# Attention output staging: one buffer each for the raw output and the inverse sums, store-completion waits one block back, and more semaphores reused from the projection stage

A Trainium2 kernel in raw Bass, reviewed for correctness before it was run.

## The reference

~~~python
import jax, jax.numpy as jnp
from jax import lax
import numpy as np
D_MODEL = 1024
BATCH = 1
SEQ = 2048
DEPTH = 1
GRID_W = 64
CTX_LEN = 256
MLA_HEADS = 8
MLA_Q_RANK = 256
MLA_KV_RANK = 128
MLA_NOPE = 64
MLA_ROPE = 32
MLA_V = 64
RET_HEADS = 8
RET_DK = 64
RET_DV = 64
RET_CHUNK = 128
N_EXPERTS = 16
EC_CAPACITY = 2
D_EXPERT = 768
Q_BLOCK = 128
ROPE_BASE = 10000.0
EPS = 1e-6
MIX_WIDTH = MLA_HEADS * MLA_V + RET_HEADS * RET_DV
IN_SIZES = (MLA_Q_RANK, MLA_KV_RANK, MLA_ROPE, RET_HEADS * RET_DK, RET_HEADS * RET_DK, RET_HEADS * RET_DV, RET_HEADS * RET_DV)
IN_SPLITS = tuple(int(s) for s in np.cumsum(IN_SIZES)[:-1])
D_IN = int(sum(IN_SIZES))
kernel_name = 'hybrid_mla_retention_ec_dit'
def rmsnorm(x, g):
    xf = x.astype(jnp.float32)
    y = xf * lax.rsqrt(jnp.mean(xf * xf, axis=-1, keepdims=True) + EPS)
    return (y * g.astype(jnp.float32)).astype(x.dtype)
def rope_2d(x, row, col):
    d = x.shape[-1]
    nf = d // 4
    inv = ROPE_BASE ** (-jnp.arange(nf, dtype=jnp.float32) / nf)
    ang = jnp.concatenate([row[:, None] * inv, col[:, None] * inv], axis=-1)
    cos = jnp.cos(ang)[None, :, None, :].astype(x.dtype)
    sin = jnp.sin(ang)[None, :, None, :].astype(x.dtype)
    x1, x2 = x[..., : d // 2], x[..., d // 2:]
    return jnp.concatenate([x1 * cos - x2 * sin, x1 * sin + x2 * cos], axis=-1)
def mla_qkv(cq, ckv, kr, g_q, g_kv, w_uq, w_ukv, row, col):
    B, L, _ = cq.shape
    q = (rmsnorm(cq, g_q) @ w_uq).reshape(B, L, MLA_HEADS, MLA_NOPE + MLA_ROPE)
    kv = (rmsnorm(ckv, g_kv) @ w_ukv).reshape(B, L, MLA_HEADS, MLA_NOPE + MLA_V)
    q_nope, q_rope = q[..., :MLA_NOPE], q[..., MLA_NOPE:]
    k_nope, v = kv[..., :MLA_NOPE], kv[..., MLA_NOPE:]
    k_rope = kr[:, :, None, :]
    if row is not None:
        q_rope = rope_2d(q_rope, row, col)
        k_rope = rope_2d(k_rope, row, col)
    k_rope = jnp.broadcast_to(k_rope, (B, L, MLA_HEADS, MLA_ROPE))
    return (jnp.concatenate([q_nope, q_rope], axis=-1),
            jnp.concatenate([k_nope, k_rope], axis=-1), v)
def block_attention(q, k, v):
    B, L, H, dk = q.shape
    nb = L // Q_BLOCK
    scale = dk ** -0.5
    qb = q.reshape(B, nb, Q_BLOCK, H, dk).transpose(1, 0, 2, 3, 4)
    def one_block(qblk):
        s = jnp.einsum('bqhd,bkhd->bhqk', qblk, k).astype(jnp.float32) * scale
        p = jax.nn.softmax(s, axis=-1).astype(v.dtype)
        return jnp.einsum('bhqk,bkhd->bqhd', p, v)
    out = lax.map(one_block, qb)
    return out.transpose(1, 0, 2, 3, 4).reshape(B, L, H, v.shape[-1])
def retention_qkv(rq, rk, rv, row, col):
    B, L, _ = rq.shape
    q = rq.reshape(B, L, RET_HEADS, RET_DK)
    k = rk.reshape(B, L, RET_HEADS, RET_DK) * (RET_DK ** -0.5)
    v = rv.reshape(B, L, RET_HEADS, RET_DV)
    if row is not None:
        q = rope_2d(q, row, col)
        k = rope_2d(k, row, col)
    return q, k, v
def retention_chunks(q, k, v, log_gamma, r0, inclusive):
    B, L, H, dk = q.shape
    dv = v.shape[-1]
    C = RET_CHUNK
    nc = L // C
    dt = q.dtype
    idx = jnp.arange(C, dtype=jnp.float32)
    diff = idx[:, None] - idx[None, :]
    mask = (diff >= 0) if inclusive else (diff > 0)
    decay_in = jnp.where(mask[None], jnp.exp(log_gamma[:, None, None] * jnp.maximum(diff, 0.0)[None]), 0.0)
    xi = jnp.exp(log_gamma[None, :] * (idx[:, None] + 1.0))
    zeta = jnp.exp(log_gamma[None, :] * (C - 1.0 - idx)[:, None])
    decay_chunk = jnp.exp(log_gamma * C)[None, :, None, None]
    qc = q.reshape(B, nc, C, H, dk)
    kc = k.reshape(B, nc, C, H, dk)
    vc = v.reshape(B, nc, C, H, dv)
    s = jnp.einsum('bnihd,bnjhd->bnhij', qc, kc) * decay_in.astype(dt)
    y_inner = jnp.einsum('bnhij,bnjhe->bnihe', s, vc)
    u = jnp.einsum('bnjhd,bnjhe->bnhde', kc * zeta[:, :, None].astype(dt), vc).astype(jnp.float32)
    def step(r, u_c):
        return decay_chunk * r + u_c, r
    r_fin, r_prev = lax.scan(step, r0, u.transpose(1, 0, 2, 3, 4))
    r_prev = r_prev.transpose(1, 0, 2, 3, 4).astype(dt)
    y_cross = jnp.einsum('bnihd,bnhde->bnihe', qc * xi[:, :, None].astype(dt), r_prev)
    return (y_inner + y_cross).reshape(B, L, H, dv), r_fin
def bidirectional_retention(q, k, v, qc, kc, vc, lg_f, lg_b):
    B = q.shape[0]
    r0 = jnp.zeros((B, RET_HEADS, RET_DK, RET_DV), jnp.float32)
    flip = lambda t: t[:, ::-1]
    yc_f, rc_f = retention_chunks(qc, kc, vc, lg_f, r0, True)
    y_f, _ = retention_chunks(q, k, v, lg_f, rc_f, True)
    yc_b, rc_b = retention_chunks(flip(qc), flip(kc), flip(vc), lg_b, r0, False)
    y_b, _ = retention_chunks(flip(q), flip(k), flip(v), lg_b, rc_b, False)
    return y_f + flip(y_b), yc_f + flip(yc_b)
def retention_out(y, gate, g_ret):
    B, L, H, dv = y.shape
    yf = y.astype(jnp.float32)
    mu = jnp.mean(yf, axis=-1, keepdims=True)
    var = jnp.mean(jnp.square(yf - mu), axis=-1, keepdims=True)
    yn = ((yf - mu) * lax.rsqrt(var + EPS)).reshape(B, L, H * dv) * g_ret.astype(jnp.float32)
    return yn.astype(y.dtype) * jax.nn.silu(gate)
def hybrid_mixer(h, hc, row, col, w_in, g_q, g_kv, w_uq, w_ukv, exp_f, exp_b, g_ret, w_o, want_ctx):
    B, S, _ = h.shape
    Lc = hc.shape[1]
    cq, ckv, kr, rq, rk, rv, rg = jnp.split(h @ w_in, IN_SPLITS, axis=-1)
    cq_c, ckv_c, kr_c, rq_c, rk_c, rv_c, rg_c = jnp.split(hc @ w_in, IN_SPLITS, axis=-1)
    q_a, k_a, v_a = mla_qkv(cq, ckv, kr, g_q, g_kv, w_uq, w_ukv, row, col)
    q_ac, k_ac, v_ac = mla_qkv(cq_c, ckv_c, kr_c, g_q, g_kv, w_uq, w_ukv, None, None)
    o_att = block_attention(q_a, jnp.concatenate([k_a, k_ac], axis=1), jnp.concatenate([v_a, v_ac], axis=1))
    lg_f = jnp.log1p(-jnp.exp2(-exp_f.astype(jnp.float32)))
    lg_b = jnp.log1p(-jnp.exp2(-exp_b.astype(jnp.float32)))
    q_r, k_r, v_r = retention_qkv(rq, rk, rv, row, col)
    q_rc, k_rc, v_rc = retention_qkv(rq_c, rk_c, rv_c, None, None)
    y_r, y_rc = bidirectional_retention(q_r, k_r, v_r, q_rc, k_rc, v_rc, lg_f, lg_b)
    y_lat = jnp.concatenate([o_att.reshape(B, S, MLA_HEADS * MLA_V), retention_out(y_r, rg, g_ret)], axis=-1) @ w_o
    if not want_ctx:
        return y_lat, None
    o_att_c = block_attention(q_ac, k_ac, v_ac)
    y_ctx = jnp.concatenate([o_att_c.reshape(B, Lc, MLA_HEADS * MLA_V), retention_out(y_rc, rg_c, g_ret)], axis=-1) @ w_o
    return y_lat, y_ctx
def expert_choice_ffn(h, w_router, w_gate, w_up, w_down):
    B, L, D = h.shape
    cap = EC_CAPACITY * L // N_EXPERTS
    aff = jax.nn.softmax((h @ w_router).astype(jnp.float32), axis=-1)
    g, idx = lax.top_k(jnp.swapaxes(aff, 1, 2), cap)
    xs = jax.vmap(lambda hb, ib: hb[ib])(h, idx)
    a = jnp.einsum('becd,edf->becf', xs, w_gate)
    u = jnp.einsum('becd,edf->becf', xs, w_up)
    y = jnp.einsum('becf,efd->becd', jax.nn.silu(a) * u, w_down) * g[..., None].astype(h.dtype)
    return jax.vmap(lambda ib, yb: jnp.zeros((L, D), yb.dtype).at[ib.reshape(-1)].add(yb.reshape(-1, D)))(idx, y)
def setup_inputs(seed: int = 0) -> dict:
    key = jax.random.key(seed)
    ks = jax.random.split(key, 24)
    f32 = jnp.float32
    def nrm(k, shape, scale):
        return jax.random.normal(k, shape, f32) * scale
    def gain(k, shape):
        return 1.0 + 0.05 * jax.random.normal(k, shape, f32)
    L = DEPTH
    head_exp = 5.0 + jnp.arange(RET_HEADS, dtype=f32)
    return {
        'x': nrm(ks[0], (BATCH, SEQ, D_MODEL), 1.0),
        'c': nrm(ks[1], (BATCH, D_MODEL), 1.0),
        'ctx': nrm(ks[2], (BATCH, CTX_LEN, D_MODEL), 1.0),
        'c_ctx': nrm(ks[3], (D_MODEL,), 1.0),
        'w_ada': nrm(ks[4], (L, D_MODEL, 6 * D_MODEL), 0.5 * D_MODEL ** -0.5),
        'b_ada': nrm(ks[5], (L, 6 * D_MODEL), 0.02),
        'g_norm_mix': gain(ks[6], (L, D_MODEL)),
        'g_norm_ffn': gain(ks[7], (L, D_MODEL)),
        'w_in': nrm(ks[8], (L, D_MODEL, D_IN), D_MODEL ** -0.5),
        'g_q_lora': gain(ks[9], (L, MLA_Q_RANK)),
        'g_kv_lora': gain(ks[10], (L, MLA_KV_RANK)),
        'w_uq': nrm(ks[11], (L, MLA_Q_RANK, MLA_HEADS * (MLA_NOPE + MLA_ROPE)), MLA_Q_RANK ** -0.5),
        'w_ukv': nrm(ks[12], (L, MLA_KV_RANK, MLA_HEADS * (MLA_NOPE + MLA_V)), MLA_KV_RANK ** -0.5),
        'ret_exp_fwd': head_exp + 0.1 * jax.random.normal(ks[13], (L, RET_HEADS), f32),
        'ret_exp_bwd': head_exp + 0.1 * jax.random.normal(ks[14], (L, RET_HEADS), f32),
        'g_ret': gain(ks[15], (L, RET_HEADS * RET_DV)),
        'w_o': nrm(ks[16], (L, MIX_WIDTH, D_MODEL), MIX_WIDTH ** -0.5),
        'w_router': nrm(ks[17], (L, D_MODEL, N_EXPERTS), D_MODEL ** -0.5),
        'w_exp_gate': nrm(ks[18], (L, N_EXPERTS, D_MODEL, D_EXPERT), D_MODEL ** -0.5),
        'w_exp_up': nrm(ks[19], (L, N_EXPERTS, D_MODEL, D_EXPERT), D_MODEL ** -0.5),
        'w_exp_down': nrm(ks[20], (L, N_EXPERTS, D_EXPERT, D_MODEL), D_EXPERT ** -0.5),
        'g_final': gain(ks[21], (D_MODEL,)),
    }
def reference(x, c, ctx, c_ctx, w_ada, b_ada, g_norm_mix, g_norm_ffn, w_in, g_q_lora, g_kv_lora, w_uq, w_ukv, ret_exp_fwd, ret_exp_bwd, g_ret, w_o, w_router, w_exp_gate, w_exp_up, w_exp_down, g_final):
    S = x.shape[1]
    rows = S // GRID_W
    row = jnp.repeat(jnp.arange(rows, dtype=jnp.float32), GRID_W)
    col = jnp.tile(jnp.arange(GRID_W, dtype=jnp.float32), rows)
    for layer in range(DEPTH):
        last = layer == DEPTH - 1
        mod = jax.nn.silu(c) @ w_ada[layer] + b_ada[layer]
        sh1, sc1, ga1, sh2, sc2, ga2 = (m[:, None, :] for m in jnp.split(mod, 6, axis=-1))
        mod_c = jax.nn.silu(c_ctx) @ w_ada[layer] + b_ada[layer]
        csh1, csc1, cga1, csh2, csc2, cga2 = jnp.split(mod_c, 6)
        h = rmsnorm(x, g_norm_mix[layer]) * (1.0 + sc1) + sh1
        hc = rmsnorm(ctx, g_norm_mix[layer]) * (1.0 + csc1) + csh1
        y, yc = hybrid_mixer(h, hc, row, col, w_in[layer], g_q_lora[layer], g_kv_lora[layer], w_uq[layer], w_ukv[layer], ret_exp_fwd[layer], ret_exp_bwd[layer], g_ret[layer], w_o[layer], not last)
        x = x + ga1 * y
        h = rmsnorm(x, g_norm_ffn[layer]) * (1.0 + sc2) + sh2
        x = x + ga2 * expert_choice_ffn(h, w_router[layer], w_exp_gate[layer], w_exp_up[layer], w_exp_down[layer])
        if not last:
            ctx = ctx + cga1 * yc
            hc = rmsnorm(ctx, g_norm_ffn[layer]) * (1.0 + csc2) + csh2
            ctx = ctx + cga2 * expert_choice_ffn(hc, w_router[layer], w_exp_gate[layer], w_exp_up[layer], w_exp_down[layer])
    return rmsnorm(x, g_final)
_drawn_inputs = setup_inputs
def setup_inputs(seed=0):
    import zlib
    import numpy as np
    out = dict(_drawn_inputs(seed))
    spreads = {}
    factors = {'b_ada': 2.959,
     'g_norm_mix': 3.78,
     'g_norm_ffn': 4.962,
     'g_q_lora': 8.0,
     'g_kv_lora': 8.0,
     'w_uq': 3.123,
     'g_ret': 7.226}
    for name, (base, spread) in spreads.items():
        noise = np.random.default_rng([zlib.crc32(name.encode()), seed]).standard_normal(out[name].shape)
        drawn = base * np.exp(spread * noise) if base else spread * noise
        out[name] = __import__('jax').numpy.asarray(drawn.astype(out[name].dtype))
    for name, factor in factors.items():
        out[name] = (out[name] * factor).astype(out[name].dtype)
    return out
~~~

## The kernel before

This version failed with a semaphore race:

~~~text
SemaphoreRace: Activation (I-9589) waits for semaphore $177 att_out_stored >= 144, which can be met by SP (I-4442) (incremented it to 112), SP (I-4443) (incremented it to 128), SP (I-4446) (incremented it to 144) and also by SP (I-4449) (incremented it to 160), SP (I-4450) (incremented it to 176), SP (I-4453) (incremented it to 192): on hardware the wait may pass after either.
~~~

Parts that the change does not touch are left out, as marked.

~~~python
import concourse.bass as bass
from concourse import mybir
from contextlib import ExitStack, contextmanager
F32 = mybir.dt.float32
U32 = mybir.dt.uint32
ALU = mybir.AluOpType
ACT = mybir.ActivationFunctionType
AX = mybir.AxisListType
P = 128
D = 1024
KD = D // P
SEQ, CTX = 2048, 256
TC, TM = CTX // P, SEQ // P
T = TC + TM
TOK = T * P
H = 8
NOPE, ROPE, DV = 64, 32, 64
DQ = NOPE + ROPE
QR, KVR = 256, 128
LAT = QR + KVR + ROPE
RW = 512
IN_PARTS = (slice(0, LAT), slice(LAT, LAT + RW), slice(LAT + RW, LAT + 2 * RW))
GRID_W = 64
ROPE_BASE = 10000.0
EPS = 1e-6
E, CAP, FE = 16, 2 * SEQ // 16, 768
KF = FE // P
RK_SCALE = 64 ** -0.5
ATT_SCALE = float(DQ) ** -0.5
N_SHARED_ROWS = 48 + 8 + 8 + 2 + 1
ROW_BADA, ROW_GMIX, ROW_GFFN, ROW_GQ, ROW_GKV = 0, 48, 56, 64, 66
# ... lines 32 to 45 left out
class ParitySignal:
    def __init__(self, nc, ctx, name, n=1):
        self.n = n
        self.sems = [ctx.enter_context(nc.semaphore(f"{name}_{x}")) for x in ("even", "odd")]
    def wait(self, eng, turn, u):
        eng.wait_ge(self.sems[u], turn * (16 * self.n) + (2 - u) * 16 * self.n)
def signals(nc, ctx, stage, steps, dma=(), unprimed=()):
    return {n: Signal(ctx.enter_context(nc.semaphore(f"{stage}_{n}")), per, lead=0 if n in unprimed else 2,
# ... lines 54 to 61 left out
class Settled:
    def __init__(self, nc, ctx):
        self.sem = ctx.enter_context(nc.semaphore("waits_settled"))
    def __call__(self, eng):
        eng.sem_inc(self.sem, 1)
def split_tensor(nc, ctx, name, shape):
    F32R = mybir.dt.float32r
    parts = ctx.enter_context(nc.sbuf_tensor(name, shape, F32R))
# ... lines 70 to 75 left out
def stage_semaphores(nc):
    taken = []
    def sem(name):
        taken.append(nc.alloc_semaphore(name=name))
# ... lines 80 to 101 left out
def modulation(nc, ins, perm, weights, w_loaded, xt, rope, x_loaded, tables):
    with stage_semaphores(nc) as sem, ExitStack() as ctx:
        def sb(name, shape, dt=F32):
            return ctx.enter_context(nc.sbuf_tensor(name, shape, dt))
        NCH = 4
        CW = 2 * D // NCH
# ... lines 108 to 124 left out
        pcol = [ctx.enter_context(nc.psum_tensor(f"ada_col{j}", [P, 8], F32)) for j in range(2)]
        prow = [ctx.enter_context(nc.psum_tensor(f"ada_row{j}", [P, 512], F32)) for j in range(2)]
        psh = ctx.enter_context(nc.psum_tensor("shared_ps", [P, P], F32))
# ... lines 128 to 268 left out
def project(nc, ins, perm, scratch, weights, w_loaded, xt, rope, x_loaded, tables, sg, settled):
    with ExitStack() as ctx:
        def sb(name, shape, dt=F32):
            return ctx.enter_context(nc.sbuf_tensor(name, shape, dt))
# ... lines 273 to 283 left out
        MW = 256
        MODS = 4 * D // MW
# ... lines 286 to 303 left out
        banks = [ctx.enter_context(nc.psum_tensor(f"bank{b}", [P, 512], F32)) for b in range(8)]
        zero_state = ctx.enter_context(nc.semaphore("zero_state"))
        w_rounded = ctx.enter_context(nc.semaphore("w_in_rounded"))
        w_rest = ctx.enter_context(nc.semaphore("w_in_rest"))
# ... lines 308 to 659 left out
def retention(nc, ins, perm, scratch, sg, once, settled):
    with ExitStack() as ctx:
        def sb(name, shape, dt=F32):
            return ctx.enter_context(nc.sbuf_tensor(name, shape, dt))
# ... lines 664 to 691 left out
        banks = [ctx.enter_context(nc.psum_tensor(f"rbank{b}", [P, 512], F32)) for b in range(8)]
# ... lines 693 to 850 left out
        def _(act):
# ... lines 852 to 856 left out
            def evacuate_qx(r):
                sg["y_psum"].wait(act, r - 1)
                for g in range(2):
                    sg["chunk_T"].wait(act, r, 3 + g)
                    act.activation(qxT[:, 4 * g:4 * g + 4, :].rearrange("p h n -> p (h n)"), banks[4 + g][:, :], ACT.Copy).then_inc(sg["chunk_qxT"].sem, 1)
            def square(r):
                sg["y_centred"].wait(act, r)
                sg["y_var"].wait(act, r - 1, 1)
                act.activation(ysq[:, :], yc[:, :], ACT.Square).then_inc(sg["y_squared"].sem, 1)
            def store(r):
                sg["y_T"].wait(act, r)
                act.activation(mixT[:, :, bass.ds((TM - 1) * P - r * P, P)], banks[7][:, :].rearrange("p (a n) -> p a n", a=4), ACT.Copy).then_inc(sg["mix_stored"].sem, 1)
            def round_h(r, u):
                h_loaded.wait(act, r, u)
                sg["z_psum"].wait(act, r - 2)
                act.activation(hT[u][:, 0, :, :], hT_whole[u][:, 1, :, :], ACT.Copy).then_inc(sg["h_rounded"].sem, 1)
            def gate_exp(r):
                sg["z_psum"].wait(act, r, 2)
# ... lines 875 to 888 left out
            for part in range(2):
                act.wait_ge(perm["w_qg_loaded"][part], 16)
                for k in range(KD):
                    act.activation(w_hi[:, part, k, :], w_whole[:, part, k, :], ACT.Copy).then_inc(w_rounded.sem, 1)
            round_h(1, 1)
            gate_exp(0)
# ... lines 895 to 898 left out
        def _(dve):
# ... lines 900 to 921 left out
            def gate_rows(r):
                sg["gate_exp"].wait(dve, r)
                dve.tensor_scalar(gate[:, :], gate[:, :], 1.0, None, ALU.add).then_inc(sg["gate"].sem, 1)
                sg["gate"].wait(dve, r, 1)
                dve.reciprocal(gate[:, :], gate[:, :]).then_inc(sg["gate"].sem, 1)
                sg["gate"].wait(dve, r, 2)
                dve.tensor_tensor(gate[:, :], banks[1][:, :], gate[:, :], ALU.mult).then_inc(sg["gate"].sem, 1)
# ... lines 929 to 988 left out
RETENTION_STEPS = {
# ... lines 990 to 994 left out
RETENTION_ONCE = {"power_set": ("mod_row", 1), "first_carry": ("mod_psum", 2), "w_rounded": ("h_rounded", 16), "w_rest": ("h_rest", 16)}
RETENTION_ONCE_DMAS = {"g_ret_loaded": "q_stored", "context_loaded": "state_stored"}
def attention(nc, perm, scratch, sg, settled):
    NB, QB = SEQ // 512, 512
    HB = QB // 2
    S_BANKS = (0, 1, 2, 7)
    BLOCKS = H * NB
    G = 3
    GROUPS = T // G
    PAIRS = T // 2
    with ExitStack() as ctx:
        def sb(name, shape, dt=F32):
            return ctx.enter_context(nc.sbuf_tensor(name, shape, dt))
        kT, k_whole = zip(*[split_tensor(nc, ctx, f"head_kT{u}", [DQ, 2, TOK]) for u in range(2)])
        qT, q_whole = zip(*[split_tensor(nc, ctx, f"head_qT{u}", [DQ, 2, SEQ]) for u in range(2)])
        v1 = [sb(f"head_v{u}", [P, T, DV]) for u in range(2)]
        sc = [sb(f"scores{u}", [P, T, QB]) for u in range(2)]
        acc = [sb(f"prob_sums{u}", [P, G, QB]) for u in range(2)]
        mx = sb("score_max", [P, 2, QB])
        mq = sb("max_cols", [P, 4])
        mrep = mx[:, 1, :].rearrange("p (c n) -> p c n", c=4)
        o_sb = [sb(f"out_T{u}", [P, HB]) for u in range(2)]
        inv = [sb(f"sums_inverse{u}", [P, P]) for u in range(2)]
        ones = sb("ones_32", [P, 32])
        low = [ctx.enter_context(nc.psum_tensor(f"abank{b}", [P, 512], F32)) for b in range(3)]
        mx_psum = ctx.enter_context(nc.psum_tensor("max_bank", [P, 2, QB], F32))
        banks = [*low, mx_psum[:, 0, :], mx_psum[:, 1, :],
                 *[ctx.enter_context(nc.psum_tensor(f"abank{b}", [P, 512], F32)) for b in range(5, 8)]]
        kq_loaded, v_loaded = ParitySignal(nc, ctx, "head_kq_loaded", 3), ParitySignal(nc, ctx, "head_v_loaded")
        ones_set = ctx.enter_context(nc.semaphore("ones_set"))
        assert nc.sbuf_base <= perm["mix_at"], (nc.sbuf_base, perm["mix_at"])
        block = ctx.enter_context(nc.Block())
        def loop(eng, turn):
            for j in range(2 * NB):
                turn(0, j, j, True)
# ... lines 1030 to 1034 left out
        THIRD = TOK // 3
# ... lines 1036 to 1055 left out
        def _(sp):
            def load_kq(head, u):
                for dst, src in ((k_whole[u][0:NOPE, 1, :], scratch["kT_heads"][bass.ds(head, 1), :, :].rearrange("o d n -> (o d) n")),
                                 (k_whole[u][NOPE:DQ, 1, :], scratch["krT"]),
                                 (q_whole[u][:, 1, :], scratch["qT"][bass.ds(head, 1), :, CTX:].rearrange("o d n -> (o d) n"))):
                    sp.dma_start(dst, src).then_inc(kq_loaded.sems[u], 32)
            def load_v(head, u):
                v = scratch["v"].rearrange("(t p) (h d) -> p t h d", p=P, h=H)[:, :, bass.ds(head, 1), :].rearrange("p t o d -> p t (o d)")
                sp.dma_start(v1[u][:, :, :], v).then_inc(v_loaded.sems[u], 32)
            def store(head, n, b):
                sg["raw"].wait(sp, b)
                settled(sp)
                for half in range(2):
                    q = n * QB + half * HB
                    sp.dma_start(scratch["attT"][bass.ds(head * DV, DV), q:q + HB], o_sb[n % 2][64 * half:64 * half + 64, :]).then_inc(sg["out_stored"].sem, 16)
                sg["inverse"].wait(sp, b)
                settled(sp)
                q = scratch["att_inv"][bass.ds(head, 1), n * QB:(n + 1) * QB].rearrange("o (c n) -> (o c) n", c=4)
                sp.dma_start(q, inv[n % 2][0:P:32, :]).then_inc(sg["out_stored"].sem, 16)
            for u in range(2):
                load_kq(u, u)
                load_v(u, u)
            def turn(pair, j, b, more):
                if has_before(pair, j):
                    store(pair * 2 + ((j - 1) // NB), (j - 1) % NB, b - 1)
                if j % NB == NB - 2 and not final_pair(pair):
                    sg["s_psum"].wait(sp, b + 1)
                    settled(sp)
                    load_kq(pair * 2 + (2 + j // NB), j // NB)
                if j % NB == NB - 1 and not final_pair(pair):
                    sg["valued"].wait(sp, b)
                    settled(sp)
                    load_v(pair * 2 + (2 + j // NB), j // NB)
            loop(sp, turn)
            store(H - 1, NB - 1, BLOCKS - 1)
            sg["out_stored"].wait(sp, BLOCKS - 1)
        @block.gpsimd
        def _(pool):
            def turn(pair, j, b, more):
                p, a = sc[j % 2], acc[j % 2]
                sg["probs"].wait(pool, b, 2)
                sg["out_psum"].wait(pool, b - 2)
                pool.tensor_tensor(a[:, :, :], p[:, 0:G, :], p[:, G:2 * G, :], ALU.add).then_inc(sg["summed"].sem, 1)
                for g in range(2, GROUPS):
                    sg["probs"].wait(pool, b, g + 1)
                    sg["summed"].wait(pool, b, g - 1)
                    pool.tensor_tensor(a[:, :, :], a[:, :, :], p[:, g * G:(g + 1) * G, :], ALU.add).then_inc(sg["summed"].sem, 1)
            pool.memset(ones[:, :], 1.0).then_inc(ones_set, 1)
            loop(pool, turn)
        @block.tensor
        def _(pe):
            def score(u, qb, b, kt):
# ... lines 1108 to 1112 left out
                m.then_inc(sg["s_psum"].sem, 1)
            def head_ready(head, u):
                kq_loaded.wait(pe, head, u)
                v_loaded.wait(pe, head, u)
                sg["rounded"].wait(pe, head)
                sg["rest"].wait(pe, head)
            def max_rows(b):
                sg["max_keys"].wait(pe, b)
# ... lines 1121 to 1123 left out
            def max_spread(b):
                sg["max_rep"].wait(pe, b)
                sg["shifted"].wait(pe, b - 1)
                for c in range(4):
                    m = pe.transpose(banks[4][:, c * P:(c + 1) * P], mrep[:, c, :], perm["ident"][:, :])
                m.then_inc(sg["max_psum"].sem, 1)
            def weighted(u, j, b, g):
                ps, p = banks[5 + j % 2], sc[j % 2]
                if g == 0:
                    sg["raw"].wait(pe, b - 2)
                    sg["inverse"].wait(pe, b - 2)
                sg["probs"].wait(pe, b, g + 1)
                for kt in range(g * G, (g + 1) * G):
                    for half in range(2):
# ... lines 1138 to 1140 left out
            def prob_sum(j, b):
                ps, a = banks[5 + j % 2], acc[j % 2]
                sg["summed"].wait(pe, b)
                for t in range(G):
                    for c in range(4):
                        m = pe.matmul(ps[32 * c:32 * c + 32, HB:HB + P], ones[:, :], a[:, t, c * P:(c + 1) * P],
                                      start=False, stop=(t == G - 1), skip_group_check=True)
                m.then_inc(sg["out_psum"].sem, 1)
            def turn(pair, j, b, more):
                nxt = (j + 1) % (2 * NB)
# ... lines 1151 to 1158 left out
                for g in range(GROUPS):
# ... lines 1160 to 1164 left out
                    if not more and g == 3:
                        prob_sum((j - 1) % 2, b - 1)
                m.then_inc(sg["valued"].sem, 1)
            sg["rounded"].wait(pe, 0)
            sg["rest"].wait(pe, 0)
# ... lines 1170 to 1178 left out
        def _(act):
            def split(head, u, n):
                kq_loaded.wait(act, head, u)
                for x, whole, c in thirds(u, n):
                    act.activation(x[:, 0, c], whole[:, 1, c], ACT.Copy).then_inc(sg["rounded"].sem, 1)
            def copy_scores(j, b, g):
                sg["summed"].wait(act, b - 2, max(g, 1))
                for kt in range(g * G, (g + 1) * G):
                    sg["s_psum"].wait(act, b, kt + 1)
                    act.activation(sc[j % 2][:, kt, :], banks[S_BANKS[kt % 4]][:, :], ACT.Copy).then_inc(sg["scores"].sem, 1)
            def probabilities(j, b, g):
                x = sc[j % 2][:, g * G:(g + 1) * G, :]
                sg["shifted"].wait(act, b, g + 1)
                act.activation(x, x, ACT.Exp, scale=ATT_SCALE).then_inc(sg["probs"].sem, 1)
            def raw_output(j, b):
                sg["out_psum"].wait(act, b)
                sg["out_stored"].wait(act, b - 2)
                act.activation(o_sb[j % 2][:, :], banks[5 + j % 2][:, 0:HB], ACT.Copy).then_inc(sg["raw"].sem, 1)
            def turn(pair, j, b, more):
                probabilities(j, b, 0)
                if more:
                    sg["valued"].wait(act, b - 1)
                    for g in range(3):
                        copy_scores((j + 1) % 2, b + 1, g)
                probabilities(j, b, 1)
                if more:
                    for g in range(3, GROUPS):
                        copy_scores((j + 1) % 2, b + 1, g)
                    if has_before(pair, j):
                        raw_output((j - 1) % 2, b - 1)
# ... lines 1209 to 1221 left out
        def _(dve):
            def split(head, u, n):
                for i, (x, whole, c) in enumerate(thirds(u, n)):
                    sg["rounded"].wait(dve, head, 2 * n + i + 1)
                    dve.tensor_tensor(x[:, 1, c], whole[:, 1, c], x[:, 0, c].bitcast(F32), ALU.subtract).then_inc(sg["rest"].sem, 1)
            def maximum(j, b, n):
# ... lines 1228 to 1230 left out
                if n == 1:
                    sg["max_psum"].wait(dve, b - 1)
                    sg["shifted"].wait(dve, b - 1)
                    dve.tensor_tensor(dst[:, :, :], s[:, 0:2, :], s[:, 2:4, :], ALU.max).then_inc(sg["max_keys"].sem, 1)
                else:
# ... lines 1236 to 1239 left out
                dve.tensor_tensor(mx[:, 0, :], mx[:, 0, :], mx[:, 1, :], ALU.max).then_inc(sg["max_keys"].sem, 1)
            def spread(b):
                sg["max_T"].wait(dve, b)
                dve.tensor_reduce(mq[:, :], banks[3].rearrange("p (c n) -> p c n", c=4), axis=AX.X, op=ALU.max).then_inc(sg["max_rep"].sem, 1)
                sg["max_rep"].wait(dve, b, 1)
                dve.tensor_copy(mrep, last(mq[:, :], P)).then_inc(sg["max_rep"].sem, 1)
            def shift(j, b, g):
                x = sc[j % 2][:, g * G:(g + 1) * G, :]
                sg["max_psum"].wait(dve, b)
                dve.tensor_tensor(x, x, mid(banks[4], G), ALU.subtract).then_inc(sg["shifted"].sem, 1)
            def inverse(j, b):
                sg["raw"].wait(dve, b)
                sg["out_stored"].wait(dve, b - 2)
                dve.reciprocal(inv[j % 2][:, :], banks[5 + j % 2][:, HB:HB + P]).then_inc(sg["inverse"].sem, 1)
            def turn(pair, j, b, more):
                for g in range(2, GROUPS):
                    shift(j, b, g)
                if more:
                    for n in range(1, PAIRS):
                        maximum((j + 1) % 2, b + 1, n)
                    fold(b + 1)
                if has_before(pair, j):
                    inverse((j - 1) % 2, b - 1)
                if more:
                    spread(b + 1)
                    split_next(split, pair, j)
                    for g in (0, 1):
                        shift((j + 1) % 2, b + 1, g)
                else:
                    inverse(j % 2, b)
            for n in range(3):
                split(0, 0, n)
            for n in range(1, PAIRS):
                maximum(0, 0, n)
            fold(0)
            spread(0)
            for g in (0, 1):
                shift(0, 0, g)
            loop(dve, turn)
ATTENTION_STEPS = {"rounded": 6, "rest": 6, "s_psum": 18, "scores": 18, "max_keys": 9, "max_T": 1, "max_rep": 2,
                   "max_psum": 1, "shifted": 6, "probs": 6, "summed": 5, "valued": 1, "out_psum": 1, "raw": 1, "inverse": 1, "out_stored": 3}
ATTENTION_DMAS = ("out_stored",)
def mix_out(nc, ins, perm, scratch, sg, w_loaded, settled):
    with ExitStack() as ctx:
        def sb(name, shape, dt=F32):
            return ctx.enter_context(nc.sbuf_tensor(name, shape, dt))
        w_o, w_o_whole = split_tensor(nc, ctx, "w_o_sb", [P, 2, KD, D])
        w_r = sb("w_router_sb", [P, KD, E])
        mt, mt_whole = zip(*[split_tensor(nc, ctx, f"mix_tile{u}", [P, 2, KD, P]) for u in range(2)])
        KH = KD // 2
        xt = [sb(f"x_again{u}", [P, D]) for u in range(2)]
        x2 = [sb(f"x2_tile{u}", [P, D]) for u in range(2)]
        xn = sb("x2_normed", [P, D])
# ... lines 1293 to 1302 left out
        banks = [ctx.enter_context(nc.psum_tensor(f"obank{b}", [P, 512], F32)) for b in range(7)]
        x_loaded, att_loaded = ParitySignal(nc, ctx, "x_again_loaded"), ParitySignal(nc, ctx, "att_tile_loaded", 3)
        r_loaded = ctx.enter_context(nc.semaphore("w_router_loaded"))
        power = sb("x2_minus_half", [P, 1])
        power_set = ctx.enter_context(nc.semaphore("x2_minus_half_set"))
        ffn_folded = ctx.enter_context(nc.semaphore("ffn_rows_folded"))
# ... lines 1309 to 1320 left out
        def _(sp):
            def load(row, u):
                sp.dma_start(xt[u][:, :], ins["x_all"][bass.ds(row, P), :]).then_inc(x_loaded.sems[u], 32)
            def load_att(token, u):
                sp.dma_start(mt_whole[u][:, 1, 0:KH, :], scratch["attT"].rearrange("(k p) n -> p k n", p=P)[:, :, bass.ds(token, P)]).then_inc(att_loaded.sems[u], 32)
                for w in range(2):
                    heads = scratch["att_inv"].rearrange("(o k w) n -> w o k n", o=1, w=2)[w, :, :, bass.ds(token, P)]
                    sp.dma_start(inv[u][64 * w:64 * w + 64, :, :], heads.to_broadcast([64, KH, P])).then_inc(att_loaded.sems[u], 32)
            load(CTX, 0)
            load_att(0, 0)
            load_att(P, 1)
            for half in range(2):
                c = slice(half * 512, (half + 1) * 512)
                for g in range(2):
                    k = slice(4 * g, 4 * g + 4)
                    sp.dma_start(w_o_whole[:, 1, k, c], ins["w_o"][0].rearrange("(k p) n -> p k n", p=P)[:, k, c]).then_inc(w_loaded[2 * half + g].sem, 16)
            load(CTX + P, 1)
            sp.dma_start(ga1[:, :], scratch["mod_rows"][:, 0:D].partition_broadcast(P)).then_inc(r_loaded, 16)
# ... lines 1339 to 1355 left out
        def _(pool):
            def mix_rest(m, u):
                x = mt[u]
                for n, whole in enumerate((mt_whole[u][:, 1, 0:KH, :], mixT[:, :, bass.ds(m * P, P)])):
                    k = slice(n * KH, (n + 1) * KH)
                    sg["mix_rounded"].wait(pool, m, n + 1)
                    settled(pool)
                    pool.tensor_tensor(x[:, 1, k, :], whole, x[:, 0, k, :].bitcast(F32), ALU.subtract).then_inc(sg["mix_rest"].sem, 1)
            def turn(m, u, behind, ahead):
                sg["x2_rstd"].wait(pool, m, 1)
                sg["x2_normed"].wait(pool, m - 1)
                settled(pool)
                pool.tensor_scalar(st[:, 1:2], st[:, 0:1], EPS, None, ALU.add).then_inc(sg["x2_rstd"].sem, 1)
                sg["x2_rstd"].wait(pool, m, 2)
                pool.tensor_tensor(st[:, 1:2], st[:, 1:2], power[:, 0:1], ALU.pow).then_inc(sg["x2_rstd"].sem, 1)
                if ahead:
                    mix_rest(m + 2, u)
# ... lines 1373 to 1378 left out
        def _(pe):
            def y_half(m, u, half, first):
                for k in range(KD):
                    if first and k % 4 == 0:
                        sg["w_o_rest"].wait(pe, 0, 2 * half + k // 4 + 1)
                    for n, (mp, wp) in enumerate(((0, 0), (0, 1), (1, 0))):
                        x = pe.matmul(banks[2 * u + half][:, :], mt[u][:, mp, k, :], w_o[:, wp, k, half * 512:(half + 1) * 512],
                                      start=(k == 0 and n == 0), stop=(k == KD - 1 and n == 2))
                x.then_inc(sg["y_psum"].sem, 1)
            def transposes(m):
                sg["x2_normed"].wait(pe, m)
                for g in range(2):
                    sg["h2T"].wait(pe, m - 1)
                    for k in range(4):
                        x = pe.transpose(banks[4 + g][:, k * P:(k + 1) * P], xn[:, (4 * g + k) * P:(4 * g + k + 1) * P], perm["ident"][:, :])
                    x.then_inc(sg["x2T_psum"].sem, 1)
            def router(m):
                sg["h2T"].wait(pe, m)
                sg["router_exp"].wait(pe, m - 1)
                pe.wait_ge(r_loaded, 64)
                for k in range(KD):
                    x = pe.matmul(banks[6][:, 0:E], h2T[:, k, :], w_r[:, k, :], start=(k == 0), stop=(k == KD - 1))
                x.then_inc(sg["r_psum"].sem, 1)
            def turn(m, u, behind, ahead):
                sg["mix_rest"].wait(pe, m)
                sg["x2"].wait(pe, m - 2)
                y_half(m, u, 0, behind == 0)
# ... lines 1406 to 1415 left out
        def _(act):
            def round_mix(m, u):
                sg["y_psum"].wait(act, m - 2)
                sg["att_scaled"].wait(act, m)
                settled(act)
                for n, whole in enumerate((mt_whole[u][:, 1, 0:KH, :], mixT[:, :, bass.ds(m * P, P)])):
                    act.activation(mt[u][:, 0, n * KH:(n + 1) * KH, :], whole, ACT.Copy).then_inc(sg["mix_rounded"].sem, 1)
            def softmax(m):
                sg["router"].wait(act, m, 1)
                act.activation(lg[:, :], banks[6][:, 0:E], ACT.Exp, bias=soft[:, 0:1], accum_out=soft[:, 1:2]).then_inc(sg["router_exp"].sem, 1)
            def turn(m, u, behind, ahead):
                sg["x2"].wait(act, m)
                sg["x2_rstd"].wait(act, m - 1)
                act.activation(junk[:, :], x2[u][:, :], ACT.Square, scale=D ** -0.5, accum_out=st[:, 0:1]).then_inc(sg["x2_rstd"].sem, 1)
                if behind == 2:
                    softmax(m - 2)
# ... lines 1432 to 1434 left out
            for n in range(4):
                act.wait_ge(w_loaded[n].sem, w_loaded[n].start + 16)
                c, k = slice(n // 2 * 512, n // 2 * 512 + 512), slice(n % 2 * 4, n % 2 * 4 + 4)
                act.activation(w_o[:, 0, k, c], w_o_whole[:, 1, k, c], ACT.Copy).then_inc(sg["w_o_rounded"].sem, 1)
            round_mix(1, 1)
            loop(act, turn)
# ... lines 1441 to 1443 left out
        def _(dve):
            def scale_att(m, u):
                att_loaded.wait(dve, m, u)
                settled(dve)
                x = mt_whole[u][:, 1, 0:KH, :]
                dve.tensor_tensor(x, x, inv[u][:, :, :], ALU.mult).then_inc(sg["att_scaled"].sem, 1)
            def router(m):
                for g in range(2):
                    sg["x2T_psum"].wait(dve, m, g + 1)
                    sg["r_psum"].wait(dve, m - 1)
                    dve.tensor_copy(h2T[:, 4 * g:4 * g + 4, :].rearrange("p k n -> p (k n)"), banks[4 + g][:, :]).then_inc(sg["h2T"].sem, 1)
            def largest(m):
                sg["r_psum"].wait(dve, m)
                dve.tensor_reduce(soft[:, 0:1], banks[6][:, 0:E], axis=AX.X, op=ALU.max, negate=True).then_inc(sg["router"].sem, 1)
            def probabilities(m):
                sg["router_exp"].wait(dve, m)
                dve.reciprocal(soft[:, 2:3], soft[:, 1:2]).then_inc(sg["router"].sem, 1)
                sg["router"].wait(dve, m, 2)
                dve.tensor_scalar(aff[:, :, bass.ds(m, 1)].rearrange("p e o -> p (e o)"), lg[:, :], soft[:, 2:3], None, ALU.mult).then_inc(sg["router"].sem, 1)
            def turn(m, u, behind, ahead):
                x_loaded.wait(dve, m, u)
                sg["x2_stored"].wait(dve, m - 2)
                sg["x2_normed"].wait(dve, m - 2)
                for half in range(2):
                    c = slice(half * 512, (half + 1) * 512)
                    sg["y_psum"].wait(dve, m, half + 1)
                    dve.tensor_tensor(x2[u][:, c], banks[2 * u + half][:, :], ga1[:, c], ALU.mult).then_inc(sg["x2"].sem, 1)
                    if half == 0 and behind == 2:
                        largest(m - 2)
                sg["x2"].wait(dve, m, 2)
                dve.tensor_tensor(x2[u][:, :], x2[u][:, :], xt[u][:, :], ALU.add).then_inc(sg["x2"].sem, 1)
                if behind:
                    router(m - 1)
                sg["x2_rstd"].wait(dve, m, 1)
                sg["xn_stored"].wait(dve, m - 1)
                sg["x2T_psum"].wait(dve, m - 1)
                sg["x2_rstd"].wait(dve, m)
                dve.scalar_tensor_tensor(xs[:, :], x2[u][:, :], st[:, 1:2], ffn_rows[:, 1, :], ALU.mult, ALU.mult).then_inc(sg["x2_scaled"].sem, 1)
                sg["x2_scaled"].wait(dve, m)
                settled(dve)
                dve.tensor_tensor(xn[:, :], xs[:, :], ffn_rows[:, 0, :], ALU.add).then_inc(sg["x2_normed"].sem, 1)
# ... lines 1485 to 1490 left out
            for n in range(4):
                sg["w_o_rounded"].wait(dve, 0, n + 1)
                c, k = slice(n // 2 * 512, n // 2 * 512 + 512), slice(n % 2 * 4, n % 2 * 4 + 4)
                dve.tensor_tensor(w_o[:, 1, k, c], w_o_whole[:, 1, k, c], w_o[:, 0, k, c].bitcast(F32), ALU.subtract).then_inc(sg["w_o_rest"].sem, 1)
            dve.wait_ge(r_loaded, 64)
            dve.scalar_tensor_tensor(ffn_rows[:, 1, :], ffn_rows[:, 1, :], 1.0, g_ffn[:, :], ALU.add, ALU.mult).then_inc(ffn_folded, 1)
            dve.wait_ge(ffn_folded, 1)
            loop(dve, turn)
            largest(TM - 2)
            probabilities(TM - 2)
            router(TM - 1)
            largest(TM - 1)
            probabilities(TM - 1)
MIX_OUT_STEPS = {"x2": 3, "x2_stored": 1, "x2_normed": 1, "xn_stored": 1, "y_psum": 2, "h2T": 2,
                 "x2T_psum": 2, "r_psum": 1, "router": 3, "router_exp": 1, "x2_rstd": 3, "att_scaled": 1}
MIX_OUT_STEPS_AGAIN = {"x2_scaled": ("x_normed", 1), "mix_rounded": ("k_rows", 2), "mix_rest": ("v_rows", 2), "w_o_rounded": ("k_zeta", 4), "w_o_rest": ("ret_v", 4)}
MIX_OUT_DMAS = ("x2_stored", "xn_stored")
def experts(nc, ins, perm, scratch, out, sg, d_loaded, settled):
    Y_BANKS = (3, 4, 5, 2)
    BITS = 30
    with ExitStack() as ctx:
        def sb(name, shape, dt=F32):
            return ctx.enter_context(nc.sbuf_tensor(name, shape, dt))
        BF16 = mybir.dt.bfloat16
        F32R = mybir.dt.float32r
        M = TM
        FG = 4
        GC = 2 * P
        NG, ND = FE // GC, 2 * KF
        RING = 6
        gu_at = nc.sbuf_base
        w_gu, w_gu_whole = zip(*[split_tensor(nc, ctx, f"w_gate_up{c}", [P, 2, 2, KD, GC]) for c in range(NG)])
        HELD = 2 * 2 * KD * GC // D
        rows_in = [nc.alloc_sbuf_tensor_at(f"final_in{c}", [P, HELD, D], F32, offset=gu_at + c * HELD * D * 4) for c in range(M // HELD)]
        w_d, w_d_whole = zip(*[split_tensor(nc, ctx, f"w_down{i}", [P, 2, 512]) for i in range(RING)])
        HALF = M // 2
        SEG = P // E
        ROUNDS = BITS // 2
# ... lines 1529 to 1575 left out
        banks = [ctx.enter_context(nc.psum_tensor(f"ebank{b}", [P, 512], F32)) for b in range(8)]
        consts_loaded = ctx.enter_context(nc.semaphore("search_consts_loaded"))
        gu_loaded = [ctx.enter_context(nc.semaphore(f"w_gate_up_loaded{c}")) for c in range(NG)]
        picked = ctx.enter_context(nc.semaphore("pick_steps"))
        counted = ctx.enter_context(nc.semaphore("search_counted"))
        steps_set = ctx.enter_context(nc.semaphore("search_steps_set"))
        values_split = ctx.enter_context(nc.semaphore("token_values_split"))
        values_rest = ctx.enter_context(nc.semaphore("token_values_rest"))
        picked_pe = ctx.enter_context(nc.semaphore("pick_sums"))
        g_loaded = ctx.enter_context(nc.semaphore("g_final_loaded"))
        in_loaded = [ctx.enter_context(nc.semaphore(f"final_in_loaded{g}")) for g in range(M // FG)]
        squared = ctx.enter_context(nc.semaphore("final_squared"))
        rstd = ctx.enter_context(nc.semaphore("final_rstd"))
        normed = ctx.enter_context(nc.semaphore("final_normed"))
        stored = ctx.enter_context(nc.semaphore("final_stored"))
        own_gathered = ctx.enter_context(nc.semaphore("own_rows_gathered"))
        own_summed = ctx.enter_context(nc.semaphore("own_rows_summed"))
        own_squared = ctx.enter_context(nc.semaphore("own_rows_squared"))
        own_rstd = ctx.enter_context(nc.semaphore("own_rows_rstd"))
        own_normed = ctx.enter_context(nc.semaphore("own_rows_normed"))
        own_stored = ctx.enter_context(nc.semaphore("own_rows_stored"))
        block = ctx.enter_context(nc.Block())
        aff = perm["aff"]
        LAST = E - 1
# ... lines 1600 to 1725 left out
        def _(pe):
            PASSES = ((0, 0), (0, 1), (1, 0))
# ... lines 1728 to 2067 left out
EXPERT_STEPS = {"gu_psum": 6, "d_psum": 12, "slots": 4, "gathered": 2, "scattered": 2, "rows_added": 1, "y_rows": 4, "one_hot": 18,
                "slots_psum": 1, "xT_psum": 4, "gate_exp": 6, "hidden": 12}
EXPERT_STEPS_AGAIN = {"gu_rounded": ("x_rstd", 6), "gu_rest": ("xT_psum", 6),
# ... lines 2071 to 2073 left out
EXPERT_DMAS = ("gathered", "scattered")
PROJECT_STEPS = {
# ... lines 2076 to 2082 left out
PROJECT_DMAS = ("kr_stored", "k_stored", "v_stored", "rk_stored", "rv_stored", "h_stored", "state_stored", "q_stored", "mod_stored")
def program(nc, ins, out, stages=9, dbg=None):
    with ExitStack() as ctx:
        def sb(name, shape, dt=F32):
            return ctx.enter_context(nc.sbuf_tensor(name, shape, dt))
        def dram(name, shape):
            return nc.dram_tensor(name, shape, F32).ap()
# ... lines 2090 to 2120 left out
        perm["w_qg_loaded"] = [ctx.enter_context(nc.semaphore(f"w_{n}_loaded")) for n in ("query", "gate")]
# ... lines 2122 to 2124 left out
        with ExitStack() as mixer:
            def msb(name, shape):
                return mixer.enter_context(nc.sbuf_tensor(name, shape, F32))
# ... lines 2128 to 2133 left out
            with ExitStack() as projection:
                weights = {n: projection.enter_context(nc.sbuf_tensor(f"w_{n}_sb", shape, F32)) for n, shape in
                           (("uq", [P, 2, H * DQ]), ("k", [P, H, NOPE]), ("v", [P, H, DV]))}
                weights["in"], weights["in_whole"] = split_tensor(nc, projection, "w_in_sb", [P, 2, KD, LAT + 2 * RW])
                w_loaded = [projection.enter_context(nc.semaphore(f"proj_weights_loaded{n}")) for n in range(4)]
                xt = [projection.enter_context(nc.sbuf_tensor(f"x_tile{u}", [P, D], F32)) for u in range(2)]
                rope = projection.enter_context(nc.sbuf_tensor("rope_rows", [P, 2, 2 * 64 + 2 * ROPE], F32))
                x_loaded, tables = (ParitySignal(nc, projection, n) for n in ("x_loaded", "tables_loaded"))
                modulation(nc, ins, perm, weights, w_loaded, xt, rope, x_loaded, tables)
                project(nc, ins, perm, scratch, weights, w_loaded, xt, rope, x_loaded, tables, proj, settled)
            if stages >= 2:
                turns = {"state_stored": T, "h_rounded": T, "h_rest": T}
                once = {n: proj[old].again(turns.get(old, TM), per) for n, (old, per) in RETENTION_ONCE.items()}
                once.update({n: proj[old].again(turns.get(old, TM), 1, 16) for n, old in RETENTION_ONCE_DMAS.items()})
                retention(nc, ins, perm, scratch, reten, once, settled)
        if stages >= 3:
            attention(nc, perm, scratch, atten, settled)
        perm["aff"] = sb("affinities", [P, E, TM])
        if stages >= 4:
            mixo.update({n: proj[old].again(T, per) for n, (old, per) in MIX_OUT_STEPS_AGAIN.items()})
            w_o_loaded = [proj[old].again(T, 1) for old in ("z_latent", "k_psum", "v_psum", "u_psum")]
            mix_out(nc, ins, perm, scratch, mixo, w_o_loaded, settled)
        if stages >= 5:
            expt.update({n: proj[old].again(T, per) for n, (old, per) in EXPERT_STEPS_AGAIN.items()})
            d_loaded = [proj[old].again(T, 1) for old in PROJECT_DMAS[:6]]
            experts(nc, ins, perm, scratch, out, expt, d_loaded, settled)
        if dbg is not None:
            with nc.semaphore("dbgs") as ds_, nc.Block() as blk:
                @blk.sync
# ... lines 2163 to 2166 left out
_INS = ["c", "c_ctx", "w_ada", "b_ada", "g_norm_mix", "g_norm_ffn", "w_in", "g_q_lora", "g_kv_lora", "w_uq", "w_ukv",
# ... lines 2168 to 2200 left out
def kernel(**inputs):
# ... lines 2202 to 2207 left out
    ins = {n[3:]: nc.dram_tensor(n, a.shape, mybir.dt.from_np(a.dtype), kind="ExternalInput").ap()
           for n, a in arrays.items()}
    out = nc.dram_tensor("out_rows", (1, SEQ, D), F32, kind="ExternalOutput").ap()
# ... lines 2211 to 2214 left out
~~~

## The change

The change removes the ambiguous wait on `out_stored`. The raw head output and the inverse of the probability sums each get one SBUF buffer, and their writers wait for the stores of the block just before, so stores of two blocks never share the counter in flight. Four attention signals (`summed`, `valued`, `raw`, `inverse`) and `att_scaled` of the output mix also continue on semaphores that the projection stage has finished with, offset by their final counts, which lowers the semaphore total.

~~~diff
--- before.py
+++ after.py
@@ -1012,10 +1012,10 @@
         acc = [sb(f"prob_sums{u}", [P, G, QB]) for u in range(2)]
         mx = sb("score_max", [P, 2, QB])
         mq = sb("max_cols", [P, 4])
         mrep = mx[:, 1, :].rearrange("p (c n) -> p c n", c=4)
-        o_sb = [sb(f"out_T{u}", [P, HB]) for u in range(2)]
-        inv = [sb(f"sums_inverse{u}", [P, P]) for u in range(2)]
+        o_sb = sb("out_T", [P, HB])
+        inv = sb("sums_inverse", [P, P])
         ones = sb("ones_32", [P, 32])
         low = [ctx.enter_context(nc.psum_tensor(f"abank{b}", [P, 512], F32)) for b in range(3)]
         mx_psum = ctx.enter_context(nc.psum_tensor("max_bank", [P, 2, QB], F32))
         banks = [*low, mx_psum[:, 0, :], mx_psum[:, 1, :],
@@ -1066,13 +1066,13 @@
                 sg["raw"].wait(sp, b)
                 settled(sp)
                 for half in range(2):
                     q = n * QB + half * HB
-                    sp.dma_start(scratch["attT"][bass.ds(head * DV, DV), q:q + HB], o_sb[n % 2][64 * half:64 * half + 64, :]).then_inc(sg["out_stored"].sem, 16)
+                    sp.dma_start(scratch["attT"][bass.ds(head * DV, DV), q:q + HB], o_sb[64 * half:64 * half + 64, :]).then_inc(sg["out_stored"].sem, 16)
                 sg["inverse"].wait(sp, b)
                 settled(sp)
                 q = scratch["att_inv"][bass.ds(head, 1), n * QB:(n + 1) * QB].rearrange("o (c n) -> (o c) n", c=4)
-                sp.dma_start(q, inv[n % 2][0:P:32, :]).then_inc(sg["out_stored"].sem, 16)
+                sp.dma_start(q, inv[0:P:32, :]).then_inc(sg["out_stored"].sem, 16)
             for u in range(2):
                 load_kq(u, u)
                 load_v(u, u)
             def turn(pair, j, b, more):
@@ -1191,10 +1191,10 @@
                 sg["shifted"].wait(act, b, g + 1)
                 act.activation(x, x, ACT.Exp, scale=ATT_SCALE).then_inc(sg["probs"].sem, 1)
             def raw_output(j, b):
                 sg["out_psum"].wait(act, b)
-                sg["out_stored"].wait(act, b - 2)
-                act.activation(o_sb[j % 2][:, :], banks[5 + j % 2][:, 0:HB], ACT.Copy).then_inc(sg["raw"].sem, 1)
+                sg["out_stored"].wait(act, b - 1)
+                act.activation(o_sb[:, :], banks[5 + j % 2][:, 0:HB], ACT.Copy).then_inc(sg["raw"].sem, 1)
             def turn(pair, j, b, more):
                 probabilities(j, b, 0)
                 if more:
                     sg["valued"].wait(act, b - 1)
@@ -1248,10 +1248,10 @@
                 sg["max_psum"].wait(dve, b)
                 dve.tensor_tensor(x, x, mid(banks[4], G), ALU.subtract).then_inc(sg["shifted"].sem, 1)
             def inverse(j, b):
                 sg["raw"].wait(dve, b)
-                sg["out_stored"].wait(dve, b - 2)
-                dve.reciprocal(inv[j % 2][:, :], banks[5 + j % 2][:, HB:HB + P]).then_inc(sg["inverse"].sem, 1)
+                sg["out_stored"].wait(dve, b - 1)
+                dve.reciprocal(inv[:, :], banks[5 + j % 2][:, HB:HB + P]).then_inc(sg["inverse"].sem, 1)
             def turn(pair, j, b, more):
                 for g in range(2, GROUPS):
                     shift(j, b, g)
                 if more:
@@ -1276,9 +1276,10 @@
             for g in (0, 1):
                 shift(0, 0, g)
             loop(dve, turn)
 ATTENTION_STEPS = {"rounded": 6, "rest": 6, "s_psum": 18, "scores": 18, "max_keys": 9, "max_T": 1, "max_rep": 2,
-                   "max_psum": 1, "shifted": 6, "probs": 6, "summed": 5, "valued": 1, "out_psum": 1, "raw": 1, "inverse": 1, "out_stored": 3}
+                   "max_psum": 1, "shifted": 6, "probs": 6, "out_psum": 1, "out_stored": 3}
+ATTENTION_STEPS_AGAIN = {"summed": ("q_psum", 5), "valued": ("q_rows", 1), "raw": ("q_roped", 1), "inverse": ("qT_psum", 1)}
 ATTENTION_DMAS = ("out_stored",)
 def mix_out(nc, ins, perm, scratch, sg, w_loaded, settled):
     with ExitStack() as ctx:
         def sb(name, shape, dt=F32):
@@ -1501,10 +1502,10 @@
             router(TM - 1)
             largest(TM - 1)
             probabilities(TM - 1)
 MIX_OUT_STEPS = {"x2": 3, "x2_stored": 1, "x2_normed": 1, "xn_stored": 1, "y_psum": 2, "h2T": 2,
-                 "x2T_psum": 2, "r_psum": 1, "router": 3, "router_exp": 1, "x2_rstd": 3, "att_scaled": 1}
-MIX_OUT_STEPS_AGAIN = {"x2_scaled": ("x_normed", 1), "mix_rounded": ("k_rows", 2), "mix_rest": ("v_rows", 2), "w_o_rounded": ("k_zeta", 4), "w_o_rest": ("ret_v", 4)}
+                 "x2T_psum": 2, "r_psum": 1, "router": 3, "router_exp": 1, "x2_rstd": 3}
+MIX_OUT_STEPS_AGAIN = {"x2_scaled": ("x_normed", 1), "mix_rounded": ("k_rows", 2), "mix_rest": ("v_rows", 2), "w_o_rounded": ("k_zeta", 4), "w_o_rest": ("ret_v", 4), "att_scaled": ("ret_k", 1)}
 MIX_OUT_DMAS = ("x2_stored", "xn_stored")
 def experts(nc, ins, perm, scratch, out, sg, d_loaded, settled):
     Y_BANKS = (3, 4, 5, 2)
     BITS = 30
@@ -2146,8 +2147,9 @@
                 once = {n: proj[old].again(turns.get(old, TM), per) for n, (old, per) in RETENTION_ONCE.items()}
                 once.update({n: proj[old].again(turns.get(old, TM), 1, 16) for n, old in RETENTION_ONCE_DMAS.items()})
                 retention(nc, ins, perm, scratch, reten, once, settled)
         if stages >= 3:
+            atten.update({n: proj[old].again(TM, per) for n, (old, per) in ATTENTION_STEPS_AGAIN.items()})
             attention(nc, perm, scratch, atten, settled)
         perm["aff"] = sb("affinities", [P, E, TM])
         if stages >= 4:
             mixo.update({n: proj[old].again(T, per) for n, (old, per) in MIX_OUT_STEPS_AGAIN.items()})
~~~

## The check

The check is the build for the chip, then a run in the instruction-level simulator with its race detector on. The run must end, and the outputs must be finite and agree with the reference within bounds. The ways it can end:

A. it passes
B. a data race: two accesses to the same memory (SBUF, PSUM or DRAM) that nothing orders, a PSUM bank conflict among them
C. a semaphore race: a wait that different increments can meet, or an increment or clear that is not ordered with a wait and can change what the wait sees
D. deadlock or hang: instructions wait on each other for ever, whether the build finds the cycle, the simulator stops, or the run times out
E. NaN or inf turns up in an output or on the way
F. wrong values: finite, but they differ from the reference by more than the check allows
G. a read of memory that was never written or still holds another tile's data, or an access out of bounds
H. the build refuses the kernel: no space, an operand or instruction that the hardware rules do not allow, or a check of the builder such as low-precision accumulation
I. the chip stops the program with an error

## The review, before the run

**out_stored, ACT wait.** The signal counts 3 DMAs of 16 per block on a lead of 2 blocks (96). The old wait of block 2 was 144, with block 1's stores to 192 free to be in flight. Now `raw_output(b)` waits for block b-1, which is 96 + 48b. SP issues block b's stores only after `sg["raw"].wait(sp, b)`, and `raw(b)` is incremented by the activation behind that wait. At the wait the total that can be issued equals the threshold, so no other increment can meet it. Block 2 waits for 192, and 208 cannot exist yet.

**out_stored, DVE wait.** `inverse(b)` first waits `raw(b)`, then `out_stored` for b-1. By then SP may have issued the two output halves of block b, so increments above the threshold are unordered with this wait. However, `raw(b)` already implies that ACT saw 96 + 48b, so every needed increment happened before. The wait is redundant. A detector that tracks known increments accepts it, and the earlier report, which lists only increments above 96, suggests that this one does.

**o_sb and inv.** Each has one writer and is read only by SP's DMAs. All three stores of b-1 have landed before ACT overwrites `o_sb`, and before DVE overwrites `inv`. SP reads `inv` after `sg["inverse"].wait(sp, b)`. Safe.

**Deadlock.**
- `raw_output(b-1)` in ACT turn b needs the stores of b-2, which SP issues at the head of turn b-1.
- Those need `inverse(b-2)`, which DVE does in turn b-1 before `spread(b)`. ACT's `probabilities(b, 0)` already depends on that point.
- SP's own waits (`s_psum` of b+1, `valued` of b) come after `store(b-1)` and depend on PE work of the same turn.
- In the last turn DVE does `inverse(b-1)` then `inverse(b)`, and SP stores in the same order. No cycle found.

**PSUM.** Banks 5 and 6 still alternate by block. `weighted` waits for `raw` and `inverse` of b-2, and DVE reads a bank only after ACT's `raw`. `prob_sum` with `start=False` lands on columns whose bits `weighted`'s first matmul cleared. Unchanged.

**Reused semaphores, values.** `proj[old].again(TM, per)` must start at the old signal's final count. The q signals should run for the 16 latent tiles. `q_stored` is already reused with TM in retention, and the run got past that stage, which supports TM for `q_psum`, `q_rows`, `q_roped` and `qT_psum`. Waits with negative turns, such as `sg["summed"].wait(act, b - 2, max(g, 1))`, go down to start - 9. With at least 16 increments behind it the start is higher, so these pass at once, as priming would allow.

**Reused semaphores, overlap.** Retention takes `mod_row`, `mod_psum`, `h_rounded`, `h_rest`, `q_stored` and `state_stored`. None is taken again here. Apart from the new `att_scaled` entry, `ret_k` is absent from `MIX_OUT_STEPS_AGAIN`, `w_o_loaded` and `d_loaded`. `att_scaled` is waited only by ACT for turn m, and T turns fits `ret_v` and `k_zeta`.

**Shapes and numerics.** `inv[0:P:32, :]` gives 4 rows for the `(o c) n` destination, as before. In `load_att`, head 2k + w on partitions 64w matches `attT`. SBUF use falls. No arithmetic changes.

**Least trust.** First is `ret_k`: the middle of `EXPERT_STEPS_AGAIN` is not shown, and if it continues the same semaphore, its waits would pass 16 counts early. Second is the unreached output mix. `sg["x2_stored"].wait(dve, m - 2)` has the old pattern unless SP's part that is not shown waits for the previous store before issuing the next, or an earlier wait of DVE already implies the count.

Chances: A 0.63, B 0.11, C 0.13, D 0.06, E 0.01, F 0.03, G 0.01, H 0.02, I 0.00.

Forecast: A

## The result

The version passed the check. It also gave the right result on a Trainium2 chip.

## Why

**The wait that raced.** The earlier report gives the numbers. `att_out_stored` carried 96 before the first store. Three DMAs of 16 took it to 144, and the next three to 192. ACT waited for 144 while all six could be in flight, so the later three could stand in for the earlier three. The Trainium skill's page "DMA: Bandwidth & Descriptors" says why that matters on hardware: a DMA's increments arrive in parts from up to 16 engines, so a later DMA can fill an earlier one's count.

**ACT after the change.** `sg["out_stored"].wait(act, b - 1)` asks for 96 + 48b, which is the lead of 96 plus everything the stores of blocks 0 to b-1 can add. The next store is behind `sg["raw"].wait(sp, b)`, and `raw` for block b is incremented by the activation after ACT's wait. At block 2 the threshold is 192 and an increment to 208 cannot yet exist. No substitute increment is left.

**DVE after the change.** DVE has the same threshold, but SP may already have issued the two output halves of block b, worth 32. What saves it is the line in front, `sg["raw"].wait(dve, b)`. It implies that ACT already saw the full 96 + 48b, so the second wait can no longer be met early. The passing run shows that the detector accepts this.

**One buffer each.** Block b's overwrite of `o_sb` comes after all three stores of b-1 have landed. `inv` has the same cover through `raw`. Keeping `b - 2` in ACT with a single `o_sb` would let the activation overwrite bytes that the store of b-1 may still be reading, a data race (not run).

**No cycle from the tighter wait.** `raw_output` of b-1 sits in ACT's turn b. It needs the stores of b-2, which SP issues at the head of its turn b-1, before its later waits on `s_psum` and `valued`. Those stores need `inverse` of b-2, which DVE performs in its turn b-1, before `spread`. In the last turn DVE performs `inverse` of b-1 and then of b. Swapping those two would close a cycle: DVE would wait for `raw` of b, ACT for the stores of b-1, and SP for `inverse` of b-1 (not run).

The final `sg["out_stored"].wait(sp, BLOCKS - 1)` asks for 96 + 48·32 = 1632, which equals the total.

**Semaphores carried over.** The four attention signals continue with `again(TM, per)`, and `att_scaled` with `T`. If the old signals run for the 16 latent tiles, passing `T` (18) for them would set the start too high and leave waits unmet (not run). The pass supports the chosen counts, as does the existing `again(turns.get(old, TM), 1, 16)` for `q_stored`.

Early waits such as `sg["summed"].wait(act, b - 2, max(g, 1))` fall at most nine below the start. The old signal has left at least 16 there if it gave one increment per tile.

**What is not settled.** The buffers, the wait distance and the semaphore reuse changed together. The counts show that the distance cures the reported race. No run shows whether the single buffers or the reuse were needed. Keeping two buffers with the `b - 1` waits should also remove that race (not run). The run passes `sg["x2_stored"].wait(dve, m - 2)`, but the printed code does not show what orders its stores.

## On a chip

A simulator pass is not by itself a proof for the hardware; the skill page on DMA describes how a DMA's increments arrive there in parts. Here a Trainium2 run also gave the right result, and the code's full-count wait in ACT makes the landing order within a block immaterial.

## The review in hindsight

The forecast was right. The deciding step was comparing each threshold with the most that could have been issued: "At the wait the total that can be issued equals the threshold, so no other increment can meet it."

The second useful step was not treating DVE's wait the same way. The review saw that two stores of block b may already be in flight there and closed the point through `raw(b)`. That the detector would accept it was inferred from the earlier report's list starting above 96, and the pass bears it out.

The deadlock walk put the dependency of ACT on DVE through SP, now one block closer, in turn order, which the tighter wait made necessary.

One statement was firmer than its support: "lands on columns whose bits `weighted`'s first matmul cleared" quotes no line for the flag of that matmul. It was unchanged code and did not affect the result. The two places named as least trusted, `ret_k` and `x2_stored`, gave no trouble in the run.

## What to carry to other kernels

One mend is to wait for everything issued so far; check then that the next issue depends on the waiter, since otherwise the ambiguity can remain. For a second waiter on the same count, check whether an earlier wait of its own already implies the full count. After tightening such a wait, walk the engines again in turn order for a new cycle.
